# A change to a kernel

A Trainium2 kernel in raw Bass. Each change is traced through the code before it is run; then its result is given, and at the end why.

## The inputs

From the reference program:

~~~python
D_MODEL = 1024
BATCH = 1
SEQ = 512
DEPTH = 1
DEC_BATCH = 8
DEC_SEQ = 4
PAST_LEN = 1024
PAGE_SIZE = 128
EPS = 1e-6
SSD_HEAD_DIM = 64
SSD_INNER = D_MODEL
SSD_HEADS = SSD_INNER // SSD_HEAD_DIM
SSD_GROUPS = 4
SSD_HPG = SSD_HEADS // SSD_GROUPS
SSD_STATE = 128
SSD_CONV = 4
SSD_CHUNK = 128
SSD_CONV_DIM = SSD_INNER + 2 * SSD_GROUPS * SSD_STATE
ATT_HEADS = 8
ATT_HEAD_DIM = 128
ATT_KV_HEADS = 2
ATT_GROUP = ATT_HEADS // ATT_KV_HEADS
IDX_HEADS = 8
IDX_DIM = 64
TOPK_MAX = 256
Q_BLOCK = 128
N_BUCKETS = 32
MAX_DISTANCE = 128
SC_WIDTH = D_MODEL
SC_KERNEL = 3
N_EXPERT_GROUPS = 4
EXPERTS_PER_GROUP = 8
N_EXPERTS = N_EXPERT_GROUPS * EXPERTS_PER_GROUP
EXPERT_FF = 256
TOP_K_EXPERTS = 2
N_IN = sum(IN_SIZES)
kernel_name = "hybrid_ssd_dsa_shortconv_hmoe_step"
F32 = jnp.float32
~~~

The reference program's inputs, by name, type and shape:

~~~text
x_prompt: float32 [1, 512, 1024]
x_sample: float32 [8, 4, 1024]
c_prompt: float32 [1, 1024]
c_sample: float32 [8, 1024]
cache_k: float32 [1, 80, 128, 2, 128]
cache_v: float32 [1, 80, 128, 2, 128]
cache_kidx: float32 [1, 80, 128, 64]
state_ssm: float32 [1, 8, 16, 64, 128]
state_ssm_conv: float32 [1, 8, 3, 2048]
state_sc_conv: float32 [1, 8, 2, 1024]
page_table: int32 [8, 8]
ada_w: float32 [1, 1024, 6144]
ada_b: float32 [1, 6144]
norm1_w: float32 [1, 1024]
norm2_w: float32 [1, 1024]
w_in: float32 [1, 1024, 11352]
ssm_conv_w: float32 [1, 4, 2048]
ssm_conv_b: float32 [1, 2048]
ssm_dt_bias: float32 [1, 16]
ssm_a_log: float32 [1, 16]
ssm_d: float32 [1, 16]
ssm_norm_w: float32 [1, 1024]
sc_conv_w: float32 [1, 3, 1024]
rel_bias: float32 [32, 8]
w_out_ssm: float32 [1, 1024, 1024]
w_out_att: float32 [1, 1024, 1024]
w_out_sc: float32 [1, 1024, 1024]
w_o: float32 [1, 1024, 1024]
router_group_w: float32 [1, 1024, 4]
router_expert_w: float32 [1, 1024, 32]
exp_w_gate: float32 [1, 32, 1024, 256]
exp_w_up: float32 [1, 32, 1024, 256]
exp_w_down: float32 [1, 32, 256, 1024]
final_norm_w: float32 [1024]
~~~

## The kernel

This version passes the check below. Parts that the changes do not touch are left out, as marked.

~~~python
from collections import defaultdict
from contextlib import ExitStack
import numpy as np
import concourse.bass as bass
from concourse import mybir
F32 = mybir.dt.float32
I32 = mybir.dt.int32
U32 = mybir.dt.uint32
ACT = mybir.ActivationFunctionType
ALU = mybir.AluOpType
AX = mybir.AxisListType.X
P = 128
D = 1024
DC = D // P
# ... lines 15 to 18 left out
NT = SEQ + NEW
# ... lines 20 to 32 left out
XBC = 16
K_SSD, K_SC = 4, 3
SEG_P, SEG_S = K_SSD - 1 + SEQ, K_SSD - 1 + NS
W_XB = SEG_P + NB * SEG_S
SSEG_P, SSEG_S = K_SC - 1 + SEQ, K_SC - 1 + NS
W_SC = SSEG_P + NB * SSEG_S
NE, FF = 32, 256
NG, EPG = 4, 8
NP = NE // 2
CAP = 64
# ... lines 43 to 50 left out
RING = 8
# ... lines 52 to 59 left out
T_MERGE = T_SHORT + 16
T_O = T_MERGE + 32
# ... lines 62 to 106 left out
CONST_AT = {}
_at = 0
for _name, _a in shape_constants().items():
    CONST_AT[_name] = (_at, _a.shape[1])
    _at += _a.shape[1]
CONST_W = _at
PARAM_AT = {}
_at = 0
for _name, _w in (("ada_b", 48), ("norm1", 8), ("norm2", 8), ("final", 8), ("conv_w", XBC * K_SSD),
                  ("conv_b", XBC), ("sc_w", 8 * K_SC), ("dt_bias", H_SSD), ("a_log", H_SSD), ("d_skip", 8),
                  ("ssm_norm", 8), ("rel_bias", H_ATT), ("c", DC * NSEQ), ("router", DC * 36),
                  ("conv_prev", XBC * NB * (K_SSD - 1)), ("sc_prev", 8 * NB * (K_SC - 1))):
    PARAM_AT[_name] = (_at, _w)
    _at += _w
PARAM_W = _at
class Link:
    def __init__(self, eng, sem, counts):
        self.eng, self.sem, self.counts = eng, sem, counts
    def __call__(self, ins):
        ins.then_inc(self.sem, 1)
        self.counts[self.sem.name] += 1
        self.eng.wait_ge(self.sem, self.counts[self.sem.name])
class Arena:
    def __init__(self, tensor, size):
        self.t, self.size = tensor, size
    def at(self, start, *dims, parts=P, base=0):
        n = int(np.prod(dims))
        assert start + n <= self.size, (start, dims, self.size)
        v = self.t[base:base + parts, start:start + n]
        if len(dims) == 2:
            v = v.rearrange("p (a b) -> p a b", b=dims[1])
        if len(dims) == 3:
            v = v.rearrange("p (a b c) -> p a b c", b=dims[1], c=dims[2])
        return v
def build(nc, ins, outs):
    ctx = ExitStack()
    with ctx:
        in_use = []
        def sem(name):
            in_use.append(nc.alloc_semaphore(name=name))
            return in_use[-1]
# ... lines 148 to 155 left out
        A = Arena(ctx.enter_context(nc.sbuf_tensor("arena", [P, size], F32)), size)
# ... lines 157 to 160 left out
        a_const, a_param = take(CONST_W), take(PARAM_W)
        def const(name, parts=P):
            at, w = CONST_AT[name]
            return A.at(a_const + at, w, parts=parts)
        def param(name, parts=P):
            at, w = PARAM_AT[name]
            return A.at(a_param + at, w, parts=parts)
# ... lines 168 to 172 left out
        a_ring = take(RING * 1024)
        ring = A.at(a_ring, RING, DC * P)
        a_h = take(DC * NT)
        hT = A.at(a_h, DC, NT)
        a_x = take(DC * NT)
        xT = A.at(a_x, DC, NT)
        a_q = take(15 * NT)
        qT, kT, qiT, kiT = (A.at(a_q, 8, NT), A.at(a_q + 8 * NT, 2, NT), A.at(a_q + 10 * NT, 4, NT),
                            A.at(a_q + 14 * NT, NT))
# ... lines 182 to 184 left out
        a_xb = take(XBC * W_XB)
        xb = A.at(a_xb, XBC, W_XB)
        kidx = A.at(a_xb, NB // 2, PAST)
        part2 = A.at(a_xb + 4096, 2, HALF)
        wsum2 = A.at(a_xb + 4096 + NT, 2, 4, 512)
        t_h2 = [A.at(a_z + 4 * HALF * i, 4, HALF) for i in range(4)]
        assert 4096 + NT + 4096 <= XBC * W_XB
# ... lines 192 to 198 left out
        assert size - a_tmp >= 7174, (size - a_tmp)
        psum = ctx.enter_context(nc.psum_tensor("psum", [P, 8, 512], F32))
        pair = [psum[:, 2 * i:2 * i + 2, 0:HALF] for i in range(4)]
        QUARTERS = tuple((NEW * j, NEW) for j in range(4))
# ... lines 203 to 219 left out
        rel_dram = nc.dram_tensor("rel_dram", [H_ATT, P, REL + 1], F32).ap()
        short_dram = nc.dram_tensor("short_dram", [8, P, NT], F32).ap()
# ... lines 222 to 225 left out
        w_used = sem("w_used")
        def load_tile(sp, n):
            if n >= RING:
                sp.wait_ge(w_used, n - RING + 1)
            sp.dma_start(ring[:, n % RING, :], ins["weights"][n]).then_inc(w_full[n % RING], 16)
        def load_tiles(sp, a, b):
# ... lines 232 to 235 left out
            if a < b:
                with sp.Fori(a // RING, b // RING) as r:
                    for s in range(RING):
                        if a > 0:
                            sp.wait_ge(w_used, r * RING + (s - RING + 1))
                        sp.dma_start(ring[:, s, :], ins["weights"][bass.ds(r * RING + s, 1)].rearrange(
# ... lines 242 to 308 left out
        s_sq, s_ss, s_std, s_xn, s_h, s_hs, v_link1 = (sem(n) for n in (
# ... lines 310 to 313 left out
        rel_sb = A.at(a_x, REL, parts=H_ATT)
        near = A.at(a_x + 4 * NT, H_ATT, 2 * P)
# ... lines 316 to 323 left out
        a_sq, a_rstd = a_q, a_q + DC * NT
# ... lines 325 to 350 left out
        with nc.Block() as block:
            @block.sync
            def _(sp):
                sp.dma_start(A.at(a_param, PARAM_W), ins["params"]).then_inc(s_par, 16)
                for n in range(4):
                    load_tile(sp, n)
                sp.dma_start(A.at(a_const, CONST_W), ins["consts"]).then_inc(s_in, 16)
                for n in range(4, RING):
                    load_tile(sp, n)
                sp.dma_start(xT, ins["x"]).then_inc(s_x, 16)
                load_tiles(sp, RING, T_KI + RING)
            @block.scalar
            def _(act):
# ... lines 364 to 366 left out
                def rows_out(g):
                    act.wait_ge(w_used, 4 * g + 4)
# ... lines 369 to 373 left out
                for c in range(DC):
                    act.activation(sqT[:, c, :], xT[:, c, :], ACT.Square).then_inc(s_sq, 1)
# ... lines 376 to 382 left out
                for c in range(DC):
                    act.wait_ge(s_xn, c + 1)
# ... lines 385 to 387 left out
            def _(pe):
# ... lines 389 to 399 left out
                for g in range(2):
                    rows_ready(g)
                    modulation_half(pe, 4 * g, 4 + g, 0)
                    modulation_half(pe, 4 * g, 4 + g, 1).then_inc(w_used, 4)
# ... lines 404 to 414 left out
                modulation_half(pe, 8, 6, 1).then_inc(w_used, 4)
# ... lines 416 to 418 left out
                modulation_half(pe, 12, 7, 1).then_inc(w_used, 4)
# ... lines 420 to 422 left out
            def _(dve):
# ... lines 424 to 429 left out
                for c in range(DC):
                    dve.tensor_tensor(quarters(sqT[:, c, :]), quarters(xT[:, c, :]),
                                      psum[:, 0:4, 0:QUARTER], ALU.mult).then_inc(s_xn, 1)
# ... lines 433 to 437 left out
                dve.sem_inc(s_gain, 1)
                dve.wait_ge(s_xn, DC)
# ... lines 440 to 447 left out
            def _(sp):
                sp.dma_start(page_tab[:], ins["page_table"]).then_inc(s_pt, 16)
# ... lines 450 to 459 left out
            def _(pool):
                pool.wait_ge(s_pt, 16)
                for a in range(2):
                  with pool.Fori(0, NB // 2) as b:
                    of_seq = [pool.value_load(page_tab[0:1, bass.ds(b * PAGES + (a * (NB // 2) * PAGES + j), 1)],
                                              min_val=0, max_val=POOL - 1) for j in range(PAGES)]
                    for j in range(PAGES):
                        pool.dma_start(
                            kidx[64 * a:64 * a + 64, bass.ds(b, 1), j * PAGE:(j + 1) * PAGE].rearrange(
                                "p a n -> p (a n)"),
                            ins["pages_i"][bass.ds(of_seq[j], 1)].rearrange("a p n -> (a p) n"),
                        ).then_inc(s_kidx, 16)
            @block.tensor
            def _(pe):
                def two_tiles(w, between=()):
                    n = TWO[w][0]
                    for k, (wv, x) in enumerate(seven_operands(n, wsum2[:, w % 2], hT, t_h2)):
# ... lines 477 to 494 left out
                        mm = half_product(pe, bank_of_two(w, k), wv, x)
                        if k < 6:
                            mm.then_inc(s_prod2, 1)
                        else:
                            mm.then_inc(w_used, 2)
# ... lines 500 to 509 left out
                mm.then_inc(w_used, 1)
# ... lines 511 to 540 left out
                mm.then_inc(w_used, 2)
# ... lines 542 to 559 left out
            def _(act):
                def out(src, dst):
                    return act.activation(dst, src, ACT.Copy)
                act.wait_ge(w_used, T_KI + 1)
# ... lines 564 to 567 left out
                act.wait_ge(s_xn, DC)
# ... lines 569 to 577 left out
                for u in range(3):
# ... lines 579 to 582 left out
                    else:
                        act.wait_ge(w_used, T_V + 2)
                        out(psum[0:NEW, b, 0:256], v_tok[0:NEW, 4, :]).then_inc(s_ev2, 1)
                for k, (qt, h) in enumerate(IDX_UNITS):
# ... lines 587 to 593 left out
            def _(dve):
                link = link_of(dve, v_link2)
                dve.sem_inc(s_acc, 1)
# ... lines 597 to 612 left out
                def two_blocks(w, between=()):
                    n, dst = TWO[w]
                    for k in range(7):
                        if k < 6:
                            dve.wait_ge(s_prod2, 6 * w + k + 1)
                        else:
                            dve.wait_ge(w_used, n + 2)
# ... lines 620 to 656 left out
            yc = A.at(a_x, 8, NT)
# ... lines 658 to 671 left out
            sp4 = A.at(a_q + 10 * NT, 3, 512)
            pt4 = A.at(a_q + 10 * NT + 1536, 512)
            a_st = a_q + 10 * NT + 2048
# ... lines 675 to 693 left out
            def _(pool):
                pool.wait_ge(s_sl, 3)
                for m in range(XBC):
                    pool.memset(xb[:, m, 0:3], 0.0)
                    last = pool.tensor_copy(
                        seq_new(xb[:, m, :], SEG_P, SEG_S, 0, 3),
                        param("conv_prev").rearrange("p (m b k) -> p m b k", b=NB, k=3)[:, m])
# ... lines 701 to 710 left out
            def _(pe):
# ... lines 712 to 736 left out
                def modulation(g):
# ... lines 738 to 746 left out
                    mm.then_inc(w_used, 4)
# ... lines 748 to 781 left out
                for u in range(N_MAIN):
# ... lines 783 to 801 left out
                    project(pe, main_tile(u), pair[u % 2], hT).then_inc(w_used, 1)
# ... lines 803 to 806 left out
            def _(act):
                rest = SEQ - HALF
                def tile_out(u):
                    src = pair[u % 2]
                    act.wait_ge(w_used, main_tile(u) + 1)
# ... lines 812 to 838 left out
                for u in range(N_MAIN + 1):
# ... lines 840 to 861 left out
                    if u % 6 == 0 and u:
                        g = u // 6 - 1
                        act.wait_ge(w_used, ada_tile(g) + 4)
# ... lines 865 to 877 left out
            def _(dve):
# ... lines 879 to 900 left out
                def top_round(rows):
                    for i, s in rows:
                        dve.max(best8[0:s.shape[0], i, :], s).then_inc(s_top, 1)
                    for n, (i, s) in enumerate(rows):
# ... lines 905 to 924 left out
                def short(m):
# ... lines 926 to 949 left out
                    dve.sem_inc(s_scd, 1)
# ... lines 951 to 1016 left out
            sg5 = A.at(a_q + 10 * NT, 2, HALF)
            short5 = A.at(a_q + 11 * NT, 2, NT)
# ... lines 1019 to 1022 left out
            def eight_pages(eng, k, u, q, of_seq, landed):
                src = ins["pages_k" if u % 8 < 4 else "pages_v"]
# ... lines 1025 to 1050 left out
            def _(pe):
                pe.sem_inc(s_kvused, 2)
# ... lines 1053 to 1057 left out
                def short_half(j):
# ... lines 1059 to 1062 left out
                    for k, bank, act_of in places if j else places[::-1]:
# ... lines 1064 to 1071 left out
                        mm.then_inc(w_used if h else s_shps, 1)
# ... lines 1073 to 1130 left out
            def _(act):
                def sigmoid(j):
                    m = j // 2
                    if j % 2:
                        act.wait_ge(w_used, T_SHORT + j + 1)
# ... lines 1136 to 1175 left out
            def _(dve):
# ... lines 1177 to 1185 left out
                for a in range(2):
# ... lines 1187 to 1199 left out
                    dve.sem_inc(s_sl5, 1)
# ... lines 1201 to 1206 left out
        retire([*w_full, w_used, s_out, *s_shout])
# ... lines 1208 to 1215 left out
        early = A.at(a_x, 2 * EARLY, NT)
        states = A.at(a_sc, NB, D)
        a_s6 = a_q + 8 * NT
# ... lines 1219 to 1236 left out
        s_xn = sem("new_compact")
        xn = A.at(a_param + PARAM_AT["conv_prev"][0], XBC, NEW)
        assert PARAM_AT["sc_prev"] == (PARAM_AT["conv_prev"][0] + 384, 128)
# ... lines 1240 to 1248 left out
        bm7 = A.at(a_xb + 8 * W_XB + 1152, 2, 512)
# ... lines 1250 to 1252 left out
        cm7 = A.at(a_xb + 8 * W_XB, G_SSD, SPREAD)
# ... lines 1254 to 1257 left out
        assert G_SSD * SPREAD <= 1152 and a_s6 + 4992 <= a_z
# ... lines 1259 to 1268 left out
        merged = A.at(a_xb, DC, NT)
# ... lines 1270 to 1272 left out
        sq8 = A.at(a_xb + 8 * W_XB, 8, NT)
# ... lines 1274 to 1282 left out
        a_free = a_q + 8192
        a_sums = a_xb + DC * NT + 10 * D
# ... lines 1285 to 1287 left out
        t_h = [A.at(a_x + 4 * HALF * i, 4, HALF) for i in range(4)]
        part8 = A.at(a_s6 + 2656, 2, HALF)
        sgw = A.at(a_xb + 8 * W_XB, 2, NT)
        tmw = A.at(a_s6 + 1024, 2, NT)
        assert a_wg + 4096 + 16 * HALF <= size
# ... lines 1293 to 1296 left out
        assert PARAM_AT["c"][1] == 72
# ... lines 1298 to 1301 left out
        with nc.Block() as block:
            @block.gpsimd
            def _(pool):
# ... lines 1305 to 1307 left out
                last.then_inc(s_xn, 1)
# ... lines 1309 to 1311 left out
            def _(sp):
                sp.dma_start(states, ins["state"].rearrange("n (b d) -> n b d", b=NB)).then_inc(s_st6, 16)
# ... lines 1314 to 1317 left out
            def _(act):
# ... lines 1319 to 1333 left out
                for k, (i, g) in enumerate(C_UNITS):
# ... lines 1335 to 1349 left out
            def _(pe):
                def early_half(k):
                    n, act_of = T_MERGE + k // 2, (A.at(a_q, 8, NT), hT)[k // 2 % 2]
# ... lines 1353 to 1360 left out
                    if k % 2:
                        pe.wait_ge(s_early, k + 1)
                        pe.sem_inc(w_used, 1)
                early_half(0)
                pe.wait_ge(s_dt, 1)
                for i in range(5):
                    m = P if i < 4 else NEW
                    for k, (whole, new) in enumerate((("upto", "upto_new"), ("after", "after_new"))):
# ... lines 1369 to 1421 left out
                def new_turns():
                    pe.wait_ge(s_xn, 1)
# ... lines 1424 to 1456 left out
            def _(dve):
# ... lines 1458 to 1461 left out
                dve.sem_inc(s_v6, 1)
# ... lines 1463 to 1505 left out
                def spread_new():
                    dve.wait_ge(s_cm0, 1)
                    dve.wait_ge(s_xn, 1)
# ... lines 1509 to 1538 left out
            def _(pool):
                pool.wait_ge(s_csb, NCU)
                pool.wait_ge(s_xn, 1)
# ... lines 1542 to 1549 left out
            def _(pe):
# ... lines 1551 to 1584 left out
                for q, (a, gp) in enumerate(ROUNDS7):
# ... lines 1586 to 1619 left out
            def _(dve):
# ... lines 1621 to 1651 left out
                for q, (a, gp) in enumerate(ROUNDS7):
# ... lines 1653 to 1674 left out
            def _(act):
                def sigmoid(e):
                    act.wait_ge(w_used, T_MERGE + 2 * (EARLY + e) + 2)
# ... lines 1678 to 1701 left out
            def _(pe):
                pe.wait_ge(s_sud, 12)
                for e in range(LATE):
# ... lines 1705 to 1708 left out
                    for k, (out, act_of) in enumerate(zip(pairs_of(e), (A.at(a_q, 8, NT), hT))):
# ... lines 1710 to 1712 left out
                        project(pe, u + k, out, act_of).then_inc(w_used, 1)
# ... lines 1714 to 1726 left out
                for w in range(N_SEVEN):
                    n = T_SEVEN + 2 * w
                    act_of, t = ((hT, t_h), (zT, t_z))[w % 2]
                    for k, (wv, x) in enumerate(seven_operands(n, wsum[:, w % 2], act_of, t)):
# ... lines 1731 to 1751 left out
                        mm = half_product(pe, psum[:, (7 * w + k) % 8, 0:HALF], wv, x)
                        if k < 6:
                            mm.then_inc(s_prod, 1)
                    mm.then_inc(w_used, 2)
            @block.vector
            def _(dve):
                link = link_of(dve, v_link8)
                sum_link, act_link, took = link_of(dve, s_wsum), link_of(dve, s_asum), link_of(dve, s_took)
                def seven_blocks(w, dst):
# ... lines 1761 to 1763 left out
                    for k in range(7):
                        if k < 6:
                            dve.wait_ge(s_prod, 6 * w + k + 1)
                        else:
                            dve.wait_ge(w_used, n + 2)
# ... lines 1769 to 1775 left out
                for m in range(8):
# ... lines 1777 to 1779 left out
                    dve.sem_inc(s_gy, 1)
# ... lines 1781 to 1835 left out
            (s_onehot, s_idx, s_gath, s_scat, s_rows, s_wgu, s_wdn, s_xps, s_xsb, s_gu, s_act, s_silu12, s_aps,
             s_asb) = (sem(n) for n in (
                "slot_onehot", "gather_index", "rows_gathered", "rows_scattered", "rows_cleared", "wgu_loaded",
                "wdown_loaded", "x_turned", "x_out", "gate_up", "act_ready", "silu_ready", "act_turned", "act_out"))
            s_tabf, s_tabi, s_rankdown = sem("table_rows"), sem("table_index"), sem("ranks_lowered")
            s_wtab, v_link12 = sem("weights_out"), v_link6
# ... lines 1842 to 1856 stand in the diff
            yst = A.at(a_e + 4096, 2, D)
            actb = A.at(a_e + 6144, 2, FF)
            actT = A.at(a_e + 6656, 2, 2 * P)
            sil = A.at(a_e + 7168, 2, FF)
            tab_i = A.at(a_e + 7680, NP).bitcast(I32)
            gat_i = A.at(a_e + 7680 + NP, NP).bitcast(I32)
            assert a_e + 7680 + 2 * NP <= a_w - 192 - W_GU
            (s_sq11, s_ss11, s_std11, s_xs, s_xs7, s_xn, s_acc, s_hs11, s_rt, s_rl, s_ge, s_gi, s_pe2,
# ... lines 1865 to 1867 left out
            s_row_ps, s_row_sb, s_rank, s_slot, s_tabps, s_tabw, s_round, s_pickw = (sem(n) for n in (
# ... lines 1869 to 1873 left out
            s_h2w = [sem(f"h2_written{i}") for i in range(4)]
            acc11 = A.at(a_e + 4 * NT, NT)
            sq11 = A.at(a_e + 5 * NT, 4, NT)
            assert a_e == a_free and a_free + 10 * NT <= a_xb and a_w + 8 * D == a_sums
            a_r11 = a_w + 8 * D
# ... lines 1879 to 1884 left out
            a_r = a_r11 + NT
            NR = 5
            W_LG = NE + 8
            lg = A.at(a_r, NR, W_LG)
            g8, e8 = A.at(a_r + 220, NR, 8), A.at(a_r + 260, NR, 8)
            gi8, ei8 = A.at(a_r + 300, NR, 8), A.at(a_r + 340, NR, 8)
            gif, eif = A.at(a_r + 380, NR, 1), A.at(a_r + 385, NR, 2)
            goh = A.at(a_r + 395, NR, NG)
            gexp = A.at(a_r + 415, NR, NG)
            gsum = A.at(a_r + 435, NR)
            masked = A.at(a_r + 440, NR, NE)
            pen = A.at(a_r + 600, NR, NG)
# ... lines 1897 to 1915 stand in the diff
            h2_rows = nc.dram_tensor("h2_rows", [NT, D], F32).ap()
            y_rows = nc.dram_tensor("y_rows", [2 * NT, D], F32).ap()
            @block.sync
            def _(sp):
                sp.dma_start(xT, ins["x"]).then_inc(s_x10, 16)
            @block.tensor
            def _(pe):
                for v in range(4):
                    n = T_O + 2 * v
                    for k, (wv, x) in enumerate(seven_operands(n, sums_o[v], merged, t_m, SWAPPED)):
# ... lines 1926 to 1929 left out
                        if j == 1:
                            pe.wait_ge(s_mgw, 4)
                            pe.sem_inc(s_gu, 2)
# ... lines 1933 to 1941 left out
                        if k == 6:
                            pe.wait_ge(s_wsum, 4 * (N_SEVEN + v) + 4)
                        pe.wait_ge(s_took, 53 + j if j < 4 else max(56, 49 + j))
                        mm = half_product(pe, psum[:, (j + 4) % 8, 0:HALF], wv, x)
# ... lines 1946 to 1953 stand in the diff
                link = link_of(dve, v_link10)
                sum_link, act_link, took = link_of(dve, s_wsum), link_of(dve, s_asum), link_of(dve, s_took)
                tmp = A.at(a_r + 2420 + 2 * NR * CAP, NEW)
                def residual(m, src):
                    gate, dst, new = mods[:, 16 + m, :], xT[:, m, 0:SEQ], xT[:, m, SEQ:NT]
# ... lines 1959 to 1961 left out
                    dve.sem_inc(s_res, 1)
# ... lines 1963 to 1966 left out
                for v in range(4):
                    n = T_O + 2 * v
                    for k in range(7):
                        if k < 6:
                            dve.wait_ge(s_prod, 6 * (N_SEVEN + v) + k + 1)
                        else:
                            dve.wait_ge(w_used, n + 2)
# ... lines 1974 to 1982 left out
                dve.tensor_scalar(hT[:, 7, 0:SEQ], xT[:, 7, 0:SEQ], gain[:, 1, 7, 0:1], None,
                                  ALU.mult).then_inc(s_xs7, 1)
                dve.tensor_tensor(xn11.rearrange("p c (b t) -> p c b t", t=NS),
                                  xT[:, :, SEQ:NT].rearrange("p c (b t) -> p c b t", t=NS),
                                  gain[:, 1, :, 1:NSEQ].unsqueeze(3).to_broadcast([P, DC, NB, NS]),
                                  ALU.mult).then_inc(s_xn, 1)
            @block.scalar
            def _(act):
                act.activation(small[:, 0, 0:1], eps_col[:, 0:1], ACT.Sqrt)
                for c in range(DC):
# ... lines 1993 to 1995 left out
                    act.activation(sq11[:, c % 4, :], xT[:, c, :], ACT.Square).then_inc(s_sq11, 1)
                    if c < DC - 1:
                        act.activation(hT[:, c, 0:SEQ], xT[:, c, 0:SEQ], ACT.Identity,
                                       scale=gain[:, 1, c, 0:1]).then_inc(s_xs, 1)
# ... lines 2000 to 2004 left out
                def rows_out(i):
                    m = P if i < 4 else NEW
                    act.wait_ge(s_row_ps, i + 1)
                    if i == 4:
                        act.wait_ge(s_h2w[0], 16)
                    b = 4 - 4 * (i % 2)
                    row = rows11[0:m, i % 4, :]
# ... lines 2012 to 2015 left out
                    else:
                        act.activation(out, src, ACT.Copy).then_inc(s_row_sb, 1)
                    act.wait_ge(s_row_sb, i + 1)
                    act.dma_start(h2_rows[i * P:i * P + m, :], row).then_inc(s_h2w[i % 4], 16)
# ... lines 2020 to 2025 stand in the diff
                act.activation(p2, p2, ACT.Exp).then_inc(s_pe2, 1)
            @block.tensor
            def _(pe):
# ... lines 2029 to 2040 left out
                for c in range(DC - 1):
                    pe.wait_ge(s_xs, c + 1)
# ... lines 2043 to 2045 left out
                pe.wait_ge(s_sq11, DC)
                sums(sq11[:, 3, :], False).then_inc(s_ss11, 1)
                pe.wait_ge(s_xs7, 1)
                logits(DC - 1).then_inc(s_rl0, 1)
                pe.wait_ge(s_xn, 1)
# ... lines 2051 to 2065 left out
                def turn_rows(i):
# ... lines 2067 to 2075 left out
                    mm.then_inc(s_row_ps, 1)
# ... lines 2077 to 2079 left out
                pe.matmul(psum[:, 3, 0:4 * NE], lhsT=const("upto"),
                          rhs=both[:, 0:4, :].rearrange("p i e -> p (i e)"), start=True, stop=False)
                pe.wait_ge(s_pre, 1)
                pe.matmul(psum[:, 3, 0:4 * NE], lhsT=const("ones"),
                          rhs=pre[:, 0:4, :].rearrange("p i e -> p (i e)"), start=False, stop=True)
                at = 4 * NE
                pe.matmul(psum[:, 3, at:at + NE], lhsT=const("ones"), rhs=pre[:, 4, :], start=True, stop=False)
                pe.matmul(psum[:, 3, at:at + NE], lhsT=const("upto")[0:NEW, :],
                          rhs=both[0:NEW, 4, :], start=False, stop=True).then_inc(s_rank, 1)
                pe.matmul(psum[:, 2, 0:NE], lhsT=const("ones"), rhs=pre[:, 4, :], start=True, stop=False)
                pe.matmul(psum[:, 2, 0:NE], lhsT=const("ones")[0:NEW, :], rhs=both[0:NEW, 4, :],
                          start=False, stop=True).then_inc(s_rank, 1)
            @block.vector
            def _(dve):
                link = link_of(dve, v_link11)
                dve.memset(lg[:, 4, 0:NE + NG], 0.0)
                dve.memset(pre[:, 0, :], 0.0)
                link(dve.memset(lg[:, :, NE + NG:W_LG], -3e38))
# ... lines 2098 to 2104 left out
                dve.sem_inc(s_rcol, 1)
# ... lines 2106 to 2121 left out
                iota = const("iota")
                top_of(lg[:, :, NE:W_LG], g8, gi8)
                link(dve.tensor_copy(gif, gi8[:, :, 0:1].bitcast(U32)))
                link(dve.tensor_tensor(goh, bc(iota[:, 0:NG].unsqueeze(1), NR, NG), bc(gif, NR, NG), ALU.is_equal))
                link(dve.tensor_scalar(pen, goh, -1.0, 3e38, ALU.add, ALU.mult))
                link(dve.tensor_tensor(masked.rearrange("p i (g e) -> p i g e", e=EPG),
                                       lg[:, :, 0:NE].rearrange("p i (g e) -> p i g e", e=EPG),
# ... lines 2129 to 2131 left out
                for k in range(2):
                    last = dve.tensor_tensor(full[k], bc(iota[:, 0:NE].unsqueeze(1), NR, NE),
                                             bc(eif[:, :, k:k + 1], NR, NE), ALU.is_equal)
                link(last)
                link(dve.tensor_tensor(both, full[0], full[1], ALU.add))
                dve.sem_inc(s_rl, 1)
# ... lines 2138 to 2142 left out
                for k in range(2):
                    dve.tensor_tensor(pick[:, 0, NR * k:NR * k + NR], full[k],
                                      bc(values[:, k, :].unsqueeze(2), NR, NE), ALU.mult)
                dve.wait_ge(s_rank, 1)
                for k in range(2):
                    last = dve.scalar_tensor_tensor(tmp32[:, k], psum[:, 3, 0:NR * NE].rearrange(
                        "p (i e) -> p i e", e=NE), -1.0, full[k], ALU.add, ALU.mult)
                link(last)
                link(dve.tensor_reduce(rank, tmp32.rearrange("p k i e -> p (k i) e"), AX, ALU.add))
            @block.gpsimd
            def _(pool):
                for c in range(1, DC - 1):
                    pool.wait_ge(s_sq11, c + 1)
# ... lines 2156 to 2170 left out
                pool.tensor_tensor(by_token, by_token, dshift.unsqueeze(3).to_broadcast([P, DC, NB, NS]),
                                   ALU.add).then_inc(s_hs11, 1)
            def rounds(eng):
                eng.wait_ge(s_slot, 1)
# ... lines 2175 to 2200 stand in the diff
                pool.sem_inc(s_xps, 2)
                last_token, last_row = pool.to_reg(NT - 1), pool.to_reg(2 * NT - 1)
                n_rounds = rounds(pool)
                for k, n in enumerate((2, 1, 1, 1)):
                    pool.wait_ge(s_h2w[k], 16 * n)
                with pool.Fori(0, n_rounds) as r:
                    pool.wait_ge(s_idx, r + 1)
                    pool.wait_ge(s_rows, 1)
                    for p in range(NP + 3):
                        k = p % 2
                        if p < NP:
                            pool.wait_ge(s_xps, r * NP + (p + 1))
                            pool.sem_inc(s_passed, 1)
                            pool.indirect_dma_start(
                                out=xg[:, k, :], out_offset=None, in_=h2_rows,
                                in_offset=bass.IndirectOffsetOnAxis(gat_i[:, p:p + 1], 0),
                                bounds_check=last_token, oob_is_err=False).then_inc(gath[k], 16)
                        if p >= 3:
                            k = (p - 3) % 2
                            pool.wait_ge(s_yo, r * NP + (p - 1))
                            pool.sem_inc(s_passed, 1)
                            pool.indirect_dma_start(
                                out=y_rows, out_offset=bass.IndirectOffsetOnAxis(tab_i[:, p - 3:p - 2], 0),
                                in_=yst[:, k, :], in_offset=None,
                                bounds_check=last_row, oob_is_err=False).then_inc(scat[k], 16)
                    pool.wait_ge(scat[0], r * (8 * NP) + 8 * NP)
                    pool.wait_ge(scat[1], r * (8 * NP) + 8 * NP)
                    pool.sem_inc(s_round, 1)
                pool.sem_inc(s_scattered, 1)
            @block.tensor
            def _(pe):
                def turn_x(r, p):
                    pe.wait_ge(gath[p % 2], r * (8 * NP) + (p // 2 * 16 + 16))
                    pe.wait_ge(s_xsb, r * NP + (p + 1))
                    for c in range(DC):
                        mm = pe.transpose(psum[:, c // 4, (c % 4) * P:(c % 4) * P + P],
                                          xg[:, p % 2, c * P:c * P + P], const("ident"))
                    mm.then_inc(s_xps, 1)
# ... lines 2239 to 2249 stand in the diff
                                           start=(c == 0), stop=(c == DC - 1))
                    mm.then_inc(s_gu, 1)
                def turn_act(r, p):
                    pe.wait_ge(s_act, r * NP + (p + 3))
                    for f in range(2):
                        mm = pe.transpose(psum[:, 6, f * P:f * P + P], actb[:, p % 2, f * P:f * P + P],
                                          const("ident"))
                    mm.then_inc(s_aps, 1)
# ... lines 2258 to 2271 stand in the diff
                    if o == 0:
                        pe.wait_ge(s_onehot, n)
                    else:
                        pe.wait_ge(s_pickw, 1)
                        pe.wait_ge(s_idx, n)
                    for k in range(2):
                        for i in range(NR):
                            m = P if i < 4 else NEW
                            for e in range(2):
                                of_e = pick[0:m, o, NR * k + i].rearrange("p (a b) -> p a b", b=2)[:, :, e]
                                mm = pe.matmul(psum[CAP * e:CAP * e + CAP, 7, o * NP:o * NP + NP],
                                               lhsT=slot_of[0:m, NR * k + i, :], rhs=of_e,
# ... lines 2284 to 2296 left out
                    down(r, NP - 1)
                    slots(r + 2, 0)
                    slots(r + 2, 1)
# ... lines 2300 to 2315 stand in the diff
            def _(dve):
                def mix(r, p):
                    k = p % 2
                    dve.wait_ge(s_silu12, r * NP + (p + 1))
                    dve.tensor_tensor(actb[:, k, :], sil[:, k, :], psum[:, 2 + k, FF:2 * FF],
                                      ALU.mult).then_inc(s_act, 1)
                def y_out(r, p):
                    k = p % 2
                    dve.wait_ge(s_dn, r * NP + (p + 3))
                    if p >= 2:
                        dve.wait_ge(scat[k], r * (8 * NP) + p // 2 * 16)
                    dve.tensor_scalar(yst[:, k, :].rearrange("p (a n) -> p a n", n=512), psum[:, 4:6, :],
                                      wtab[:, p:p + 1], None, ALU.mult).then_inc(s_yo, 1)
                def one_hot_slots():
                    dve.tensor_tensor(slot_of, const("iota").unsqueeze(1).to_broadcast([P, 2 * NR, CAP]),
                                      rank.unsqueeze(2).to_broadcast([P, 2 * NR, CAP]),
# ... lines 2332 to 2337 left out
                def places(n):
                    dve.wait_ge(s_tabps, n)
                    dve.tensor_scalar(tabf, psum[:, 7, 0:NP], float(NO_ROW), None, ALU.add).then_inc(s_tabf, 1)
                    dve.wait_ge(s_tabf, n)
                    dve.tensor_copy(tab_i, tabf).then_inc(s_tabi, 1)
                    dve.wait_ge(s_tabi, n)
                    dve.tensor_scalar(gat_i, tab_i, 1, None, ALU.logical_shift_right).then_inc(s_idx, 1)
                def weights(n):
                    dve.wait_ge(s_tabw, n)
                    dve.tensor_copy(wtab, psum[:, 7, NP:2 * NP]).then_inc(s_wtab, 1)
                    dve.wait_ge(s_wtab, n)
# ... lines 2349 to 2353 left out
                link(dve.tensor_reduce(mx[:, 0:1], psum[:, 2, 0:NE], AX, ALU.max))
                link(dve.scalar_tensor_tensor(mx[:, 1:ROUNDS], const("iota")[:, 1:ROUNDS], float(CAP),
# ... lines 2356 to 2359 left out
                dve.tensor_tensor(gexp, lg[:, :, NE:NE + NG], bc(g8[:, :, 0:1], NR, NG),
# ... lines 2361 to 2369 left out
                for k in range(2):
                    last = dve.tensor_tensor(pick[:, 1, NR * k:NR * k + NR], full[k],
                                             bc(wcol[:, k, :].unsqueeze(2), NR, NE), ALU.mult)
                last.then_inc(s_pickw, 1)
                weights(1)
                dve.sem_inc(s_act, 2)
                dve.sem_inc(s_yo, 1)
                dve.sem_inc(s_xsb, 1)
                with dve.Fori(0, rounds(dve)) as r:
# ... lines 2379 to 2386 left out
                    dve.tensor_scalar(rank, rank, float(-CAP), None, ALU.add).then_inc(s_rankdown, 1)
# ... lines 2388 to 2397 left out
            yr = A.at(a_q, NR, 2 * D)
            sq13 = A.at(a_q + NR * 2 * D, DC, NT)
            rq13 = A.at(a_q + NR * 2 * D + DC * NT, QUARTER)
            tmp13 = A.at(a_q + NR * 2 * D + DC * NT + QUARTER, DC, NEW)
# ... lines 2402 to 2420 left out
            def _(pe):
                for n, i in enumerate(ORDER):
# ... lines 2423 to 2439 left out
            def _(act):
                act.wait_ge(s_scattered, 1)
                act.activation(rq13[:, 0:1], eps_col[:, 0:1], ACT.Sqrt)
                for c in range(DC):
                    act.wait_ge(s_yres, c + 1)
                    act.activation(sq13[:, c, 0:256], xT[:, c, 0:256], ACT.Square).then_inc(s_sq13, 1)
                for c in range(DC):
                    act.wait_ge(s_yres, DC + 1 + c + 1)
                    act.activation(sq13[:, c, 256:NT], xT[:, c, 256:NT], ACT.Square).then_inc(s_sq13, 1)
# ... lines 2449 to 2458 left out
            def _(dve):
# ... lines 2460 to 2465 left out
                def residual(half):
                    dve.wait_ge(s_yt, 2 if half == 0 else NR)
                    for c in range(DC):
                        dst = xT[:, c, 256 * half:256 * half + 256]
                        src = psum[:, 4 * half + c // 2, c % 2 * 256:c % 2 * 256 + 256]
                        dve.scalar_tensor_tensor(dst, src, mods[:, 40 + c, 0:1], dst, ALU.mult,
# ... lines 2472 to 2477 stand in the diff
                by_token = lambda a: a.rearrange("p c (b t) -> p c b t", t=NS)
                link(dve.tensor_tensor(
                    by_token(tmp13), psum[:, 0, 0:DC * NEW].rearrange("p (c b t) -> p c b t", b=NB, t=NS),
                    mods[:, 40:48, 1:NSEQ].unsqueeze(3).to_broadcast([P, DC, NB, NS]), ALU.mult))
                dve.tensor_tensor(xT[:, :, SEQ:NT], xT[:, :, SEQ:NT], tmp13, ALU.add).then_inc(s_yres, 1)
# ... lines 2483 to 2486 left out
                for c in range(DC):
                    dve.scalar_tensor_tensor(quarters(sq13[:, c, :]), quarters(xT[:, c, :]),
                                             param("final")[:, c:c + 1], psum[:, 2:6, 0:QUARTER],
                                             ALU.mult, ALU.mult).then_inc(s_y13, 1)
def inputs_of(x_prompt, x_sample, c_prompt, c_sample, cache_k, cache_v, cache_kidx, state_ssm, state_ssm_conv,
# ... lines 2492 to 2519 left out
    assert weights.shape[0] == T_END
# ... lines 2521 to 2527 left out
    part = {
# ... lines 2529 to 2536 left out
        "conv_prev": f(state_ssm_conv)[0].reshape(NB, 3, XBC, P).transpose(3, 2, 0, 1).reshape(P, -1),
        "sc_prev": f(state_sc_conv)[0].reshape(NB, 2, 8, P).transpose(3, 2, 0, 1).reshape(P, -1),
    }
    params = np.concatenate([part[n] for n in PARAM_AT], 1)
    assert params.shape == (P, PARAM_W)
# ... lines 2542 to 2546 left out
    w_gu = np.stack([f(exp_w_gate)[0], f(exp_w_up)[0]], 1)
    w_gu = w_gu.reshape(NE, 2, DC, P, FF).transpose(0, 3, 1, 2, 4).reshape(NE, P, 2 * DC * FF)
    w_down = f(exp_w_down)[0].reshape(NE, 2, P, D).transpose(0, 2, 1, 3).reshape(NE, P, 2 * D)
    arrays = {"weights": weights, "params": params, "consts": np.concatenate(list(shape_constants().values()), 1),
              "x": feat(x), "pages_k": pages_k, "pages_v": pages_v, "pages_i": pages_i, "state": state,
              "page_table": f(page_table).reshape(1, -1), "w_gu": w_gu, "w_down": w_down}
# ... lines 2553 to 2555 left out
def launch(nc, arrays):
    ins = {k: nc.dram_tensor(f"in_{k}", a.shape, mybir.dt.from_np(a.dtype), kind="ExternalInput").ap()
           for k, a in arrays.items()}
    outs = {k: nc.dram_tensor(f"out_{k}", s, F32, kind="ExternalOutput").ap() for k, s in OUTS.items()}
    build(nc, ins, outs)
# ... lines 2561 to 2583 left out
~~~

## The check

Each version is built for the chip and then run in the instruction-level simulator with its race detector on. The run must end, and the outputs must be finite and agree with the reference within bounds. A version can fail by a data race, a semaphore race, a deadlock, NaN or inf, wrong values, a read of memory that it has not written, or a refusal by the build. The simulator fills memory that was never written with NaN and refuses most reads of bytes that still belong to an earlier tile.

## Change 1, to the kernel above

~~~diff
--- before.py
+++ after.py
@@ -1842,15 +1842,18 @@
             s_dn, s_yo, s_gath1, s_scat1, s_wgu1, s_wdn1, s_passed = (sem(n) for n in (
                 "down_ready", "y_staged", "rows_gathered1", "rows_scattered1", "wgu_loaded1", "wdown_loaded1",
                 "dma_may_start"))
-            gath, scat, wdn_full = (s_gath, s_gath1), (s_scat, s_scat1), (s_wdn, s_wdn1)
-            wgu_full = (s_wgu, s_wgu1, sem("wgu_loaded2"))
-            GU = 3
-            GU_USES = [len(range(k, NP, GU)) for k in range(GU)]
+            gath, scat = (s_gath, s_gath1), (s_scat, s_scat1)
+            wdn_full = (s_wdn, s_wdn1, sem("wdown_loaded2"))
+            GU, DN = 7, 3
+            wgu_full = (s_wgu, s_wgu1) + tuple(sem(f"wgu_loaded{i}") for i in range(2, GU))
+            GU_USES = [len(range(k, 2 * NP, GU)) for k in range(GU)]
+            DN_USES = [len(range(k, NP, DN)) for k in range(DN)]
+            s_xmid, s_xback = sem("x_spilled_and_back"), sem("x_is_back")
+            x_mid = nc.dram_tensor("x_mid", [P, DC, NT], F32).ap()
             a_w = a_xb + DC * NT + 2 * D
             W_GU = 2 * DC * FF
-            w_gu = [(A.at(a_q, W_GU), A.at(a_q + W_GU, W_GU)), (A.at(a_ring, W_GU), A.at(a_ring + W_GU, W_GU)),
-                    (A.at(a_h, W_GU), A.at(a_w - 192 - W_GU, W_GU))]
-            w_dn = [A.at(a_w, 2, 2 * D), A.at(a_w + 4 * D, 2, 2 * D)]
+            w_gu = [A.at(at, W_GU) for at in (a_q, a_q + W_GU, a_ring, a_ring + W_GU, a_h, a_w - 192 - W_GU, a_x)]
+            w_dn = [A.at(a_w - 192 + 4 * D * k, 2, 2 * D) for k in range(DN)]
             a_e = a_q + 8192
             xg = A.at(a_e, 2, D)
             xgT = A.at(a_e + 2048, 2, DC * P)
@@ -1897,19 +1900,21 @@
             full = [A.at(a_r + 720 + 160 * k, NR, NE) for k in range(2)]
             both = A.at(a_r + 1040, NR, NE)
             tmp32 = A.at(a_r + 1200, 2, NR, NE)
-            rank = A.at(a_r + 1520, 2 * NR)
+            rank = A.at(a_param + PARAM_AT["conv_prev"][0] + 64, 2 * NR)
             p2 = A.at(a_r + 1530, NR)
             mx = A.at(a_r + 1567, 16)
-            tabf = A.at(a_r + 1583, NP)
-            pick = A.at(a_r + 1600, 2, 2 * NR, NE)
-            slot_of = A.at(a_r + 2240, 2 * NR, CAP)
+            tabf = A.at(a_param + PARAM_AT["conv_prev"][0] + 80, NP)
+            a_dead = a_const + CONST_AT["after"][0]
+            assert a_dead + 4 * NR * NE + 2 * NR * CAP <= a_const + CONST_AT["iota"][0]
+            pick = A.at(a_dead, 2, 2 * NR, NE)
+            slot_of = A.at(a_dead + 4 * NR * NE, 2 * NR, CAP)
             xn11 = A.at(a_r + 2240, DC, NEW)
             pre = A.at(a_r + 2240 + 2 * NR * CAP, NR, NE)
-            wtab = A.at(a_r + 2400 + 2 * NR * CAP, NP)
+            wtab = A.at(a_param + PARAM_AT["conv_prev"][0] + 96, NP)
             wcol = A.at(a_param + PARAM_AT["conv_prev"][0], 2, NR)
             a_keep = a_param + PARAM_AT["conv_prev"][0] + 16
             rounds_i = A.at(a_keep + 20, 1).bitcast(I32)
-            rows11 = A.at(a_xb + DC * NT - 2 * D, 4, D)
+            rows11 = A.at(a_w - 192 - 4 * D, 4, D)
             assert T_O % RING + 3 < RING and T_END - T_O == RING
             sums_o = [wsum[:, 0], A.at(a_xb + DC * NT, 4, 512)] + [
                 A.at(a_ring + (T_O + 2 * v) % RING * 1024, 4, 512) for v in range(2)]
@@ -1946,8 +1951,8 @@
                         if k < 6:
                             mm.then_inc(s_prod, 1)
                     mm.then_inc(w_used, 2)
-                    if v == 0:
-                        pe.wait_ge(w_used, T_O + 2)
+                    if v == 1:
+                        pe.wait_ge(w_used, T_O + 4)
                         pe.sem_inc(s_dn, 2)
             @block.vector
             def _(dve):
@@ -2020,6 +2025,7 @@
                 act.wait_ge(s_rcol, 1)
                 for i in range(NR):
                     rows_out(i)
+                act.dma_start(x_mid, xT).then_inc(s_xmid, 16)
                 act.wait_ge(s_gi, 1)
                 act.activation(gexp, gexp, ACT.Exp).then_inc(s_ge, 1)
                 act.wait_ge(s_pe2o, 1)
@@ -2175,26 +2181,48 @@
                 return eng.value_load(rounds_i[0:1, 0:1], min_val=1, max_val=ROUNDS)
             @block.sync
             def _(sp):
-                def gate_up_in(r, p):
-                    sp.wait_ge(s_gu, r * NP + (p if p >= GU else (2, 1, 1)[p]))
+                def gate_up_in(r, j):
+                    last = max(k for k in range(j, 2 * NP, GU))
+                    sp.wait_ge(s_gu, r * NP + (3 + (j - GU) // 2 if j >= GU else max(last // 2 + 3 - NP, 1)))
+                    sp.dma_start(w_gu[j % GU], ins["w_gu"][j]).then_inc(wgu_full[j % GU], 16)
+                def down_in(r, p):
+                    sp.wait_ge(s_dn, r * NP + (2, 1, 1)[p])
                     for e in range(2):
-                        sp.dma_start(w_gu[p % GU][e], ins["w_gu"][2 * p + e]).then_inc(wgu_full[p % GU], 16)
-                def down_in(r, p):
-                    sp.wait_ge(s_dn, r * NP + (p + 1))
-                    for e in range(2):
-                        sp.dma_start(w_dn[p % 2][:, e, :], ins["w_down"][2 * p + e]).then_inc(wdn_full[p % 2], 16)
+                        sp.dma_start(w_dn[p][:, e, :], ins["w_down"][2 * p + e]).then_inc(wdn_full[p], 16)
                 trips = sp.to_reg(1)
                 with sp.Fori(0, trips) as r:
                     gate_up_in(r, 0)
+                    gate_up_in(r, 1)
                     down_in(r, 0)
                     down_in(r, 1)
                     sp.wait_ge(w_used, T_END)
-                    gate_up_in(r, 1)
+                    gate_up_in(r, 2)
+                    gate_up_in(r, 3)
+                    sp.wait_ge(s_row_ps, NR)
+                    gate_up_in(r, 4)
+                    for k, n in enumerate((2, 1, 1, 1)):
+                        sp.wait_ge(s_h2w[k], 16 * n)
+                    gate_up_in(r, 5)
                     sp.wait_ge(s_slot, 1)
                     sp.reg_load(trips, rounds_i[0:1, 0:1])
                     sp.wait_ge(gath[0], r * (8 * NP) + 16)
-                    for p in range(2, NP):
-                        gate_up_in(r, p)
+                    sp.sem_inc(s_passed, 1)
+                    sp.wait_ge(s_xmid, r * 16 + 16)
+                    sp.sem_inc(s_passed, 1)
+                    sp.wait_ge(s_sq11, DC)
+                    sp.wait_ge(s_xs, DC - 1)
+                    sp.wait_ge(s_xs7, 1)
+                    sp.wait_ge(s_xn, 1)
+                    gate_up_in(r, 6)
+                    sp.wait_ge(s_wtab, 1)
+                    down_in(r, 2)
+                    for j in range(GU, 2 * NP):
+                        gate_up_in(r, j)
+                    sp.wait_ge(s_gu, r * NP + (3 + max(range(GU - 1, 2 * NP, GU)) // 2))
+                    sp.dma_start(xT, x_mid).then_inc(s_xmid, 16)
+                    sp.wait_ge(s_xmid, r * 16 + 32)
+                    sp.sem_inc(s_passed, 1)
+                sp.sem_inc(s_xback, 1)
             @block.gpsimd
             def _(pool):
                 pool.sem_inc(s_round, 1)
@@ -2239,11 +2267,12 @@
                 def gate_up(r, p):
                     k = p % 2
                     pe.wait_ge(s_xsb, r * NP + (p + 2))
-                    pe.wait_ge(wgu_full[p % GU], r * (32 * GU_USES[p % GU]) + (p // GU * 32 + 32))
+                    for j in (2 * p, 2 * p + 1):
+                        pe.wait_ge(wgu_full[j % GU], r * (16 * GU_USES[j % GU]) + (j // GU * 16 + 16))
                     pe.wait_ge(s_act, r * NP + (p + 1))
                     for c in range(DC):
                         for e in range(2):
-                            wv = w_gu[p % GU][e].rearrange("p (o c f) -> p c o f", o=2, c=DC)
+                            wv = w_gu[(2 * p + e) % GU].rearrange("p (o c f) -> p c o f", o=2, c=DC)
                             at = c * P + CAP * e
                             mm = pe.matmul(psum[CAP * e:CAP * e + CAP, 2 + k, :].rearrange("p (o f) -> p o f", o=2),
                                            lhsT=xgT[:, k, at:at + CAP], rhs=wv[:, c],
@@ -2258,14 +2287,14 @@
                 def down(r, p):
                     k = p % 2
                     pe.wait_ge(s_asb, r * NP + (p + 1))
-                    pe.wait_ge(wdn_full[k], r * (16 * NP) + (p // 2 * 32 + 32))
+                    pe.wait_ge(wdn_full[p % DN], r * (32 * DN_USES[p % DN]) + (p // DN * 32 + 32))
                     pe.wait_ge(s_yo, r * NP + (p + 1))
                     for h in range(2):
                         for f in range(2):
                             for e in range(2):
                                 at = f * P + CAP * e
                                 mm = pe.matmul(psum[CAP * e:CAP * e + CAP, 4 + h, :], lhsT=actT[:, k, at:at + CAP],
-                                               rhs=w_dn[k][:, e, f * D + h * 512:f * D + h * 512 + 512],
+                                               rhs=w_dn[p % DN][:, e, f * D + h * 512:f * D + h * 512 + 512],
                                                start=(f == 0), stop=(f == 1))
                     mm.then_inc(s_dn, 1)
                 def slots(n, o):
@@ -2300,16 +2329,16 @@
             @block.scalar
             def _(act):
                 def down_in(r, p):
-                    act.wait_ge(s_dn, r * NP + (p + 1))
+                    act.wait_ge(s_dn, r * NP + p)
                     for e in range(2):
-                        act.dma_start(w_dn[p % 2][:, e, :], ins["w_down"][2 * p + e]).then_inc(wdn_full[p % 2], 16)
+                        act.dma_start(w_dn[p % DN][:, e, :], ins["w_down"][2 * p + e]).then_inc(wdn_full[p % DN], 16)
                 with act.Fori(0, rounds(act)) as r:
                     for p in range(NP):
                         k = p % 2
                         act.wait_ge(s_gu, r * NP + (p + 3))
                         act.activation(sil[:, k, :], psum[:, 2 + k, 0:FF], ACT.Silu).then_inc(s_silu12, 1)
-                        if 1 <= p < NP - 1:
-                            down_in(r, p + 1)
+                        if 1 <= p < NP - 2:
+                            down_in(r, p + 2)
                         act.wait_ge(s_aps, r * NP + (p + 1))
                         act.activation(actT[:, k, :], psum[:, 6, 0:2 * P], ACT.Copy).then_inc(s_asb, 1)
             @block.vector
@@ -2472,6 +2501,7 @@
                                                  ALU.add).then_inc(s_yres, 1)
                 rows_added(0)
                 rows_added(4)
+                dve.wait_ge(s_xback, 1)
                 residual(0)
                 rows_added(2)
                 dve.wait_ge(s_yt, 3)
~~~

### Trace

1. Hunks, in order.
- Buffers: `w_gu` becomes seven single-expert slots, `w_dn` three slots. New names include `x_mid`, `s_xmid` and `s_xback`.
- Scratch: `rank`, `tabf` and `wtab` move into the `conv_prev` parameters. `pick` and `slot_of` move into the constants from `after` on. `rows11` moves down 192 words.
- PE: the `s_dn` credit of 2 moves from v=0 to v=1.
- ACT: spills `xT` to `x_mid`.
- SP: new load order, then a restore of `xT`.
- PE `gate_up` and `down`: new slot indices and counts.
- ACT `down_in`: prefetch distance 2.
- Final DVE: waits on `s_xback`.

2. Addresses. `NT` = 544, so `DC * NT` = 4352, `a_w` = a_xb+6400 and `W_GU` = 4096.
- `w_gu[5]` is a_xb+2112..6208. `rows11` at a_w-192-4D is the same range.
- `w_dn[0]` is a_w-192..a_w+3904, `w_dn[1]` runs to a_w+8000, and `w_dn[2]` to a_w+12096.
- `a_r` = a_w+8736, so `w_dn[2]` covers a_r-736..a_r+3360.
- `w_gu[6]` takes 4096 of `xT`'s 4352 words, and `w_gu[4]` the same of `hT`.
- The old scratch reached a_r+3092. `A.at` would refuse a slot past the arena end; `size` is left out, so a total cannot be formed.

3. Does the early load of `w_dn[0]` hit a live operand? `sums_o[1]` is a_xb+4352..6400, so its last 192 words overlap. PE reads it at v=1. The credit now follows `pe.wait_ge(w_used, T_O + 4)`, and `down_in(0,0)` waits for `s_dn` 2. SP therefore starts after the last matmul of v=1 is done. `rows11` ends at a_w-192, just below. Closed.

4. `w_gu` counts.
- `GU_USES` = 5,5,5,5,4,4,4, with 16 per load. For p=0, PE waits 16 on slots 0 and 1. For p=3, j=6 waits 16 on slot 6 and j=7 waits 32 on slot 0. For p=15, j=30 (slot 2) and j=31 (slot 3) each wait 80, the fifth load. In r=1 slot 2 starts from 80. All agree.
- Reuse: j=7 waits `s_gu` 3, the initial 2 plus pair 0. j=20 waits 3+6=9, pair 6, which used j=13. j=31 waits 15, pair 12, which used j=24.
- First loads of a later round: j=0 has last user 28, pair 14, so it waits 16r+1, which is 2+16(r-1)+15. j=2 has last user 30, pair 15, and waits 16r+2. j=6 has last user 27, pair 13; 16r would suffice and it waits 16r+1. No slot is overwritten early.

5. `w_dn` counts.
- `DN_USES` = 6,5,5 times 32. p=15 is slot 0 and waits 5*32+32=192, its total.
- ACT loads p=3..15: iterations 1..13 give p+2=3..15, and SP loads 0,1,2, so all sixteen are covered.
- p=3 waits `s_dn` 3, the initial 2 plus `down(0)`. p=15 waits 15, which is `down(12)`.
- Next round: slot 0 was last used by 15 and waits 16r+2. Slot 1 was last used by 13 and waits 16r+1, one stronger than needed. Slot 2 was last used by 14, 16r+1. Exact or stronger.

6. Does `w_dn[2]` destroy routing scratch? Its first load follows `sp.wait_ge(s_wtab, 1)`. `weights(1)` comes after `mx`, `gexp`, `wcol` and `pick` on DVE. PE's reads of `pre` and `both` precede `s_rank`, and the DVE code then reads their PSUM results. ACT's reads and writes of `gexp` and `p2` come before the weights made from them, and ACT's `rows_out` calls precede those in ACT order. What the later rounds use (`rank`, `tabf`, `wtab`, `pick`, `slot_of`) has moved out. Closed as far as the printed lines reach.

7. New homes. `conv_prev` is 16*8*3=384 wide. `wcol` takes 0..10, `rounds_i` is word 36, `rank` 64..74, `tabf` 80..96 and `wtab` 96..112; all distinct. `pick` (640) and `slot_of` (640) take 1280 words from `after`, and the assert ends them before `iota`. Could `ident`, `upto` or `ones`, still used, lie between? The order in `shape_constants` is left out; no printed line shows a live constant there. Each tile is written by DVE before PE reads it, `slot_of` in the partly left-out body of `one_hot_slots`.

8. The early loads.
- j=2 and 3 go to the ring after `w_used` T_END, so the last tiles and `sums_o` in it are consumed.
- j=4 goes to `hT` after `s_row_ps` 5. The turns are PE's last printed use of `hT`, and the logits come before them on PE.
- j=5 covers `rows11`. SP waits 32,16,16,16 on the four `s_h2w`, which counts row blocks 0 and 4 on the first, so the outgoing DMAs have landed.
- The new low 192 words of `rows11` lie in `merged`, whose matmuls precede the row turns on PE. Closed.

9. The `xT` spill. ACT issues `act.dma_start(x_mid, xT)` after squaring every `xT[:, c, :]`, so the residual writes were already waited for, new columns included. Before `w_gu[6]` lands, SP waits for `s_xmid` 16, `s_sq11` 8, `s_xs` 7, `s_xs7` and `s_xn`: the spill, ACT's squares and scalings, and both DVE reads. Is a printed reader missed? The matmuls shown do not take `xT`. None is.

10. The restore. SP waits `s_gu` 16r+3+13 = 16r+16, which is pairs 0..13, and pair 13 is the last reader of slot 6 (j=27). Then `x_mid` goes to `xT`. `s_xmid` goes 16 to 32 in r=0; r=1 waits 32 before j=6 and ends at 48, equal to r*16+32. The two writers of that semaphore are separated by SP's own wait. The Trainium skill's DMA page says only the full increment shows that the data landed, and each of these waits is for a full one. `s_xback` rises after the last such wait, and DVE waits on it before `residual(0)`, the first printed `xT` use of that phase. ACT's squares wait on `s_yres`, behind DVE.

11. Could SP's order deadlock? `gath[0]` needs indices, cleared rows and `s_h2w`, none of which needs j≥6. PE pairs 0..2 use j=0..5, all issued before that wait. `down(2)` needs `w_dn[2]`, issued after `s_wtab` 1, which DVE reaches before its round loop. Restoring needs pair 13 only. `s_passed` gains SP increments, and no printed line waits on it. No cycle.

12. Weighing. Nothing printed breaks a count or leaves an access unordered. The remaining doubt is the left-out layout of the constants and of the arena end. The riskiest access is the load of expert weights over `xT`; it is closed by `sp.wait_ge(s_xmid, r * 16 + 16)` with the four reader waits, and on return by `dve.wait_ge(s_xback, 1)`. The forecast is a pass.

Verdict before the run: it passes the check (chance of passing: 82 in 100).

### Result

The version passed the check. It also gave the right result on a Trainium2 chip.

## Why change 1 passed

A near version failed with a data race:

~~~text
RaceCondition: Single-core race (core 0)
WRITE(arena) without proper synchronization with prior op WRITE(arena) that updates wdown_loaded to 16, but this WRITE only waited on wdown_loaded >= 0 since its last clear or decrement (2 increments before that are not counted). The prior op is SDMA packets on HWDGE queue of SP (qSPDynamicHW) engines 0,1,2,3,4,5,6,7,8,9,10,11,12,13,14,15 (#237 on engine 0).
[cut]
~~~

From that version to this one:

~~~diff
--- before.py
+++ after.py
@@ -1915,5 +1915,5 @@
             a_keep = a_param + PARAM_AT["conv_prev"][0] + 16
             rounds_i = A.at(a_keep + 20, 1).bitcast(I32)
-            rows11 = A.at(a_xb + DC * NT - 2 * D, 4, D)
+            rows11 = A.at(a_w - 192 - 4 * D, 4, D)
             assert T_O % RING + 3 < RING and T_END - T_O == RING
             sums_o = [wsum[:, 0], A.at(a_xb + DC * NT, 4, 512)] + [
@@ -2207,5 +2207,7 @@
                     sp.reg_load(trips, rounds_i[0:1, 0:1])
                     sp.wait_ge(gath[0], r * (8 * NP) + 16)
+                    sp.sem_inc(s_passed, 1)
                     sp.wait_ge(s_xmid, r * 16 + 16)
+                    sp.sem_inc(s_passed, 1)
                     sp.wait_ge(s_sq11, DC)
                     sp.wait_ge(s_xs, DC - 1)
@@ -2220,4 +2222,5 @@
                     sp.dma_start(xT, x_mid).then_inc(s_xmid, 16)
                     sp.wait_ge(s_xmid, r * 16 + 32)
+                    sp.sem_inc(s_passed, 1)
                 sp.sem_inc(s_xback, 1)
             @block.gpsimd
~~~

The easiest place to break was the 192-word step down of `w_dn`. The code now starts its first slot at `a_w - 192`, which is a_xb+6208, because `a_w` is a_xb+6400. `rows11` used to run from `a_xb + DC * NT - 2 * D` = a_xb+2304 for 4096 words, to a_xb+6400. Its last 192 words would then lie in `w_dn[0]`.

SP loads that slot once `s_dn` is 2. Nothing printed makes the later write of the rows wait for that load. In the kernel before the change `w_dn[0]` began at `a_w`, exactly where `rows11` ended, so addresses kept them apart.

`rows11 = A.at(a_w - 192 - 4 * D, 4, D)` restores this: it ends at a_xb+6208. It then coincides with `w_gu[5]`, whose load waits for all five outgoing rows through `s_h2w`.

The near version has the old `rows11` line. Its message names a write to `arena` against the load that "updates wdown_loaded to 16", the first expert's half of `w_dn[0]`, a_xb+6208 to 8256. The other writer is not named. Likely it is `rows_out(3)`, since row slot 3 spanned a_xb+5376 to 6400. The rule, from the message, is that two writes to the same bytes must be ordered. The added `s_passed` increments order no writer of these bytes.

The trace in hindsight. The forecast was right. Step 3 decided it, with "`rows11` ends at a_w-192, just below", and step 8 covered the new overlap with `w_gu[5]` through the `s_h2w` waits. The recounts hold: slot uses 5,5,5,5,4,4,4 and 6,5,5; `s_gu` 9 for j=20; 192 for the last down load; `s_xmid` ending at 48 in the second round.

Step 2's arena end, step 6's neighbours on DVE and ACT, step 7's constant order and `one_hot_slots`, step 8's reads of `hT` and step 9's remaining readers rested partly on left-out lines. The build and simulator pass settles those for this version's simulated run. Round counts that the inputs did not reach are not run.

To carry over. When a change moves a load buffer's start down by a few words, add up the end of every scratch tile just below it and check that no later write to that tile can meet the early load.
